# A change to a kernel

A Trainium2 kernel in raw Bass. Each change is traced through the code before it is run; then its result is given, and at the end why.

## The inputs

From the reference program:

~~~python
D_MODEL = 1024
BATCH = 1
SEQ = 512
DEPTH = 1
DEC_BATCH = 8
DEC_SEQ = 8
PAST_LEN = 1024
PAGE_SIZE = 128
N_META = 16
HEAD_DIM = 64
N_HEADS = D_MODEL // 128
N_KV = N_HEADS // 4
Q_PER_KV = N_HEADS // N_KV
WINDOW = 128
ATT_BLOCK = 128
GLA_HEADS = 4
GLA_DK = D_MODEL // 2
GLA_DV = D_MODEL
GLA_HK = GLA_DK // GLA_HEADS
GLA_HV = GLA_DV // GLA_HEADS
GLA_RANK = 16
GLA_TAU = 16.0
GLA_CHUNK = 64
N_GROUPS = 4
EXP_PER_GROUP = 8
N_EXPERTS = N_GROUPS * EXP_PER_GROUP
TOP_K = 2
D_EXPERT = D_MODEL // 4
DN_ALPHA = (2.0 * DEPTH) ** 0.25
DN_BETA = (8.0 * DEPTH) ** -0.25
EPS = 1e-5
IN_WIDTHS = (N_HEADS * HEAD_DIM, N_KV * HEAD_DIM, N_KV * HEAD_DIM, GLA_DK, GLA_DK, GLA_DV, GLA_RANK, GLA_DV, 2 * D_MODEL)
kernel_name = "hybrid_swa_gla_hmoe_decoder_step"
~~~

The reference program's inputs, by name, type and shape:

~~~text
x_prompt: float32 [1, 512, 1024]
x_sample: float32 [8, 8, 1024]
state_swa_k: float32 [1, 8, 128, 2, 64]
state_swa_v: float32 [1, 8, 128, 2, 64]
state_gla: float32 [1, 8, 4, 128, 256]
meta_tokens: float32 [16, 1024]
ln_emb_g: float32 [1024]
ln_emb_b: float32 [1024]
w_in: float32 [1, 1024, 5904]
b_gate: float32 [1, 2048]
attn_sink: float32 [1, 8]
w_alpha2: float32 [1, 16, 512]
b_alpha: float32 [1, 512]
gla_norm_g: float32 [1, 1024]
w_attn_br: float32 [1, 512, 1024]
w_gla_br: float32 [1, 1024, 1024]
w_out: float32 [1, 1024, 1024]
ln1_g: float32 [1, 1024]
ln1_b: float32 [1, 1024]
w_router_group: float32 [1, 1024, 4]
b_router_group: float32 [1, 4]
w_router_expert: float32 [1, 1024, 32]
b_router_expert: float32 [1, 32]
w_exp_gate: float32 [1, 32, 1024, 256]
w_exp_up: float32 [1, 32, 1024, 256]
w_exp_down: float32 [1, 32, 256, 1024]
ln2_g: float32 [1, 1024]
ln2_b: float32 [1, 1024]
~~~

## The kernel

This version passes the check below. Parts that the changes do not touch are left out, as marked.

~~~python
import concourse.bass as bass
from concourse import mybir
from contextlib import ExitStack
P = 128
D = 1024
KC = D // P
SEQ, NB_S, T_S, N_META = 512, 8, 8, 16
NS = NB_S * T_S
TQ = SEQ + NS
T = TQ + N_META
TILES = 5
# ... lines 12 to 17 stand in the diff
CH = 64
NCH = SEQ // CH
RANK = 16
N_EXP, N_GRP, EPG, F = 32, 4, 8, 256
EPS = 1e-5
ALPHA = 2.0 ** 0.25
C_Q, C_K, C_V, C_GQ, C_GK, C_GV, C_GA, C_GR, C_GATE = 0, 512, 640, 768, 1280, 1792, 2816, 2832, 3856
MAX_PAIRS = 33
# ... lines 26 to 32 stand in the diff
RING = 4
SLOT = KC * 256
PLACE = [0, 1, 2, 4, 3, 5]
OUT_PLACE = [0, 1, 2, 3]
CONST = {}
# ... lines 38 to 41 left out
    CONST[_n] = (_at, _w)
    _at += _w
CONST_W = _at
# ... lines 45 to 49 left out
VEC_W = _at
UNITS = [("p", j, pair) for j in range(4) for pair in range(4)] + [("s", bg, kv) for bg in range(2) for kv in range(2)]
BETWEEN = [(x, i) for x in (2, 3) for i in range(TILES)]
SU_ORDER = (0, 2, 1, 3)
def beside_states(g):
# ... lines 55 to 69 stand in the diff
    o += [(("v", i), "V") for i in range(TILES)]
    o += [(("gq", g, x), "V") for g in range(GH) for x in range(2)]
    o += [(("gk", g, x), "V") for g in range(GH) for x in range(2)]
    o += [(("gv", 0, i), "V") for i in range(TILES)]
    o += [(("ktok", 0), "V"), (("ktok", 1), "V")]
# ... lines 75 to 120 left out
def layout():
    at = {}
# ... lines 123 to 126 left out
        at[n] = top
        top += -(-w * 4 // 32) * 32
    at["end"] = top
    def inside(base, items):
        x = at[base]
        for n, w in items:
            at[n] = x
            x += -(-w * 4 // 32) * 32
        return x
# ... lines 136 to 152 left out
    at["wd0"], at["wd1"], at["wd2"] = mid + 2 * GU, mid + 2 * GU + DN, mid + 4 * GU - DN
    at["wgu2"] = mid + 2 * GU + 2 * DN
    at["wd2"] = at["wgu2"] + GU
    assert at["wd2"] + DN <= at["yaT"]
    at["wgu3"], at["wd3"], at["wd4"] = at["ring"], at["ring"] + GU, at["ring"] + GU + DN
# ... lines 158 to 171 stand in the diff
    ALU, ACT, AX = mybir.AluOpType, mybir.ActivationFunctionType, mybir.AxisListType
    ORDER = job_order()
    INDEX = {k: n for n, (k, _) in enumerate(ORDER)}
    DRAINER = dict(ORDER)
# ... lines 176 to 180 left out
    LAST_USE = weight_chunks()
    CHUNKS = [n for n, _ in LAST_USE]
    AT = layout()
    ctx = ExitStack()
    with ctx:
        arena_base = -(-nc.sbuf_base // 32) * 32
        ctx.enter_context(nc.sbuf_tensor("arena", [P, AT["end"] // 4], f32))
# ... lines 188 to 201 left out
        def sem(name):
            return ctx.enter_context(nc.semaphore(name))
        const = sb("const", [P, CONST_W])
# ... lines 205 to 209 left out
        ident, tri, ones = cst("ident"), cst("tri"), cst("ones")
        bias = cst("bias").rearrange("p (h k c) -> p h k c", h=4, k=2)
        sbias = cst("sbias").rearrange("p (k c) -> p k c", k=2)
# ... lines 213 to 215 left out
        ring = sb("ring", [P, RING + 2, SLOT])
        hx = sb("osb", [P, KC, T])
        ring_r = rounded("ring", [P, RING + 2, SLOT])
# ... lines 219 to 230 left out
        qT, kT, v, vm = sb("qT", [P, 4, SEQ]), sb("kT", [P, T]), sb("v", [P, TILES, P]), sb("vm", [P, P])
# ... lines 232 to 241 left out
        h1 = sb("h1", [P, TILES, D])
# ... lines 243 to 250 left out
        wgu = [[sb(f"wgu{2 * n + a}", [P, 2, KC, F]) for a in range(2)] for n in range(NSLOT)]
        wd = [[sb(f"wd{2 * n + a}", [P, 2, D]) for a in range(2)] for n in range(NSLOT)]
        Xg, XT, Yt = sb("Xg", [P, NX, D]), sb("XT", [P, KC, P]), sb("Yt", [P, NY, D])
        sil, act_, aT = sb("sil", [P, F]), sb("act", [P, F]), sb("aT", [P, 2, P])
        rowhot, onepair = sb("rowhot", [P, 10, P]), sb("onepair", [P, 10, 3, COLS])
        tbi = ctx.enter_context(nc.sbuf_tensor("tbi", [P, 4, COLS], i32))
        tbw = ctx.enter_context(nc.sbuf_tensor("tbw", [P, COLS], f32))
        w2 = ctx.enter_context(nc.sbuf_tensor("w2", [RANK, GH * HK], f32))
        Pv, Ut = [sb(f"Pv{n}", [P, D]) for n in range(NP)], sb("Ut", [P, D])
        z_stat = small[:, 204:212]
        lst = ctx.enter_context(nc.sbuf_tensor("lst", [1, 132], i32))
        idx = ctx.enter_context(nc.sbuf_tensor("idx", [P, 4, 2], i32))
# ... lines 263 to 279 left out
        def bank(key):
            return psum[INDEX[key] % NBANK]
        h_d = nc.dram_tensor("h_spill", [TILES * P, D], f32, kind="Internal").ap()
        h1_d = nc.dram_tensor("h1_rows", [TQ, D], f32, kind="Internal").ap()
        y_d = nc.dram_tensor("first_rows", [TQ, D], f32, kind="Internal").ap()
        w2_in = sem("w2_in")
# ... lines 286 to 291 stand in the diff
        ln_in = sem("ln_in")
        wchunk = [sem(f"wchunk{n}") for n in range(RING)]
        psum_full = sem("psum_full")
        act_drained = sem("act_drained")
# ... lines 296 to 303 left out
        h_split = sem("h_split")
        h_split2 = sem("h_split2")
# ... lines 306 to 339 left out
        h1_stored = sem("h1_stored")
# ... lines 341 to 343 left out
        h1_normal = sem("h1_normal")
        pool_held = sem("pool_held")
        hot_ready = sem("hot_ready")
        tb_ready = sem("tb_ready")
# ... lines 348 to 353 stand in the diff
        gathered = [sem(f"gathered{n}") for n in range(NX)]
        y_sent = [sem(f"y_sent{n}") for n in range(NY)]
        idx_ready = sem("idx_ready")
        x_scaled, dn_half = sem("x_scaled"), sem("dn_half")
# ... lines 358 to 364 left out
        prev_in = [sem(f"prev_in{n}") for n in range(NP)]
# ... lines 366 to 371 left out
        def wait_inputs(eng):
            for i in range(TILES):
                eng.wait_ge(x_in[i], 32 if i == TILES - 1 else 16)
        def wait_full(eng, key):
            eng.wait_ge(psum_full, INDEX[key] + 1)
        def chunk_parts(n):
            slot = ring[:, PLACE[CHUNKS.index(n) % RING], :]
            w_in = A["w_in"][0].rearrange("(k p) n -> p k n", p=P)
            place = slot.rearrange("p (k n) -> p k n", n=256)
# ... lines 381 to 387 stand in the diff
            cols = {"kv": C_K, "gq": C_GQ, "gk": C_GK, "gv": C_GV, "gatesA": C_GATE, "gatesB": C_GATE + D}
            name = n if n == "kv" else n[:-1]
            if name == "gr":
                return place, [(place[:, :, P * i:P * i + P], w_in[:, :, C_GR + P * (y + 4 * i):C_GR + P * (y + 4 * i) + P])
# ... lines 392 to 394 left out
            if name == "brB":
                return place, [(place, A["w_gla_br"][0].rearrange("(k p) n -> p k n", p=P)[:, :, x:x + 256])]
            wa = A["w_attn_br"][0].rearrange("(v t p) n -> v p t n", v=2, p=HD)
            return place[:, 0:4, :], [(place[HD * kv:HD * kv + HD, 0:4, :], wa[kv][:, :, x:x + 256]) for kv in range(2)]
        def chunk(n):
# ... lines 400 to 411 stand in the diff
        def use(g, n):
            return (g % n, g // n) if isinstance(g, int) else (FIXED % n, g + (FIXED // n - FIXED))
        def x_place(g):
            return (g % NX, g // NX) if isinstance(g, int) else (FIXED % NX, g + (FIXED // NX - FIXED))
# ... lines 416 to 419 left out
        def wait_previous(eng, g):
            n, k = prev_place(g)
            eng.wait_ge(prev_in[n], k * 16)
# ... lines 423 to 426 left out
        def wo_parts(x, kc):
            at, i, c = OUT_PLACE[2 * x + kc // 4], kc // 4, slice(kc % 4 * 512, kc % 4 * 512 + 512)
            return wo_hi[x][:, i, c], ring_r[:, at, c]
        def wait_chunk(eng, n):
            c = CHUNKS.index(n)
            total = sum(len(chunk_parts(m)[1]) for k, m in enumerate(CHUNKS[:c + 1]) if k % RING == c % RING)
            eng.wait_ge(wchunk[c % RING], 16 * total)
        @block.sync
        def _(sp):
            def wo_half_in(x):
                w = A["w_out"][0].rearrange("(k p) n -> p k n", p=P)[:, :, 512 * x:512 * x + 512]
                for i in range(2):
                    sp.dma_start(wo_places[x][i].rearrange("p (k n) -> p k n", n=512), w[:, 4 * i:4 * i + 4, :])\
                      .then_inc(wo_in[x], 16)
            sp.dma_start(const[:, 0:384], A["const"][:, 0:384]).then_inc(const_in, 16)
# ... lines 442 to 449 stand in the diff
                for place, src in chunk_parts(n)[1]:
                    sp.dma_start(place, src).then_inc(wchunk[c % RING], 16)
                if n == "q1":
                    sp.dma_start(const[:, 384:CONST_W], A["const"][:, 384:CONST_W]).then_inc(tables_in, 16)
            wait_full(sp, ("gB", 7, 1))
# ... lines 455 to 464 stand in the diff
            def expert(g, a):
                return slice(g + 16 * a, g + 16 * a + 1)
            wait_full(sp, ("bB", 7, 1))
            sp.wait_ge(h_back, 16 * TILES)
            gate_up_in(expert(0, 0), 0, 0)
            wait_full(sp, ("mix", 0, TILES - 1))
            gate_up_in(expert(0, 1), 0, 1)
            wait_full(sp, ("mix", 1, TILES - 1))
# ... lines 473 to 478 left out
            wait_full(sp, ("rt", TILES - 1))
            sp.wait_ge(gathered[0], 16)
            gate_up_in(expert(2, 0), 2, 0)
            down_in(expert(2, 0), 2, 0)
            gate_up_in(expert(2, 1), 2, 1)
            down_in(expert(2, 1), 2, 1)
# ... lines 485 to 492 stand in the diff
                for a in range(2):
                    down_in(experts[a], n, a)
            for g in range(NSLOT, FIXED):
                pair_gate_up_in(g, [expert(g, a) for a in range(2)])
# ... lines 497 to 499 left out
            sp.wait_ge(list_ready, 1)
# ... lines 501 to 506 left out
            sp.wait_ge(rows_out, pairs * 32)
            sp.sem_inc(all_stored, 1)
        @block.gpsimd
        def _(pool):
# ... lines 511 to 514 left out
            for i in range(TILES):
                cols = slice(i * P, i * P + ROWS_ALL[i])
                pool.wait_ge(h_hi2, i + 1)
                pool.tensor_tensor(hT_lo[:, 4:8, cols], hx[:, 4:8, cols], hT_hi[:, 4:8, cols], ALU.subtract)\
                    .then_inc(h_split2, 1)
            pool.dma_start(wrt[:, :, 0:4], A["w_router_group"][0].rearrange("(k p) n -> p k n", p=P)).then_inc(wrt_in, 16)
            pool.dma_start(wrt[:, :, 4:36], A["w_router_expert"][0].rearrange("(k p) n -> p k n", p=P)).then_inc(wrt_in, 16)
            for b in range(2):
                k, vv = (("state_swa_k", 5), ("state_swa_v", 6))[b]
                s_in = A[k][0]
                pool.dma_start(O[vv][0][:, 0:WINDOW - T_S], s_in[:, T_S:WINDOW]).then_inc(out_done, 16)
                OUTS[0] += 1
            pool.dma_start(y_d[0:SEQ, :], A["x_prompt"][0]).then_inc(y_set, 16)
            pool.dma_start(y_d[SEQ:TQ, :], A["x_sample"].rearrange("b t d -> (b t) d")).then_inc(y_set, 16)
            wait_job(pool, ("v", 4))
            pool.dma_start(vm[0:N_META, :], v[NS:NS + N_META, 4, :]).then_inc(rows_moved, 16)
            for b in range(8):
                pool.dma_start(vn[0:T_S, b, :], v[b * T_S:b * T_S + T_S, 4, :]).then_inc(rows_moved, 16)
# ... lines 533 to 562 left out
            for i in range(TILES):
                pool.dma_start(h1[0:ROWS[i], i, :], h_d[i * P:i * P + ROWS[i], :]).then_inc(h_back, 16)
            for i in range(TILES):
                pool.wait_ge(h1_ready, i + 1)
                pool.dma_start(h1_d[i * P:i * P + ROWS[i], :], h1[0:ROWS[i], i, :]).then_inc(h1_stored, 16)
            pool.dma_start(lng, A["ln2_g"][0].partition_broadcast(P)).then_inc(ln_in, 16)
            pool.dma_start(lnb, A["ln2_b"][0].partition_broadcast(P)).then_inc(ln_in, 16)
            pool.wait_ge(h1_stored, 16 * TILES)
            pool.wait_ge(y_set, 32)
            pool.wait_ge(tb_ready, 1)
            def hold(g):
                if not isinstance(g, int):
                    pool.sem_inc(pool_held, 1)
            def gather(g, rows):
                n, _ = x_place(g)
                pool.indirect_dma_start(out=Xg[:, n, :], out_offset=None, in_=h1_d[:, :],
                                        in_offset=bass.IndirectOffsetOnAxis(ap=rows, axis=0),
                                        bounds_check=TQ - 1, oob_is_err=False).then_inc(gathered[n], 16)
            def send(g, rows):
                n, _ = y_place(g)
                pool.wait_ge(y_rows, g + 1)
                hold(g)
                pool.indirect_dma_start(out=y_d[:, :], out_offset=bass.IndirectOffsetOnAxis(ap=rows, axis=0),
                                        in_=Yt[:, n, :], in_offset=None,
                                        bounds_check=TQ - 1, oob_is_err=False).then_inc(y_sent[n], 16)
            def previous(g, rows):
                n, k = y_place(g - 1) if isinstance(g, int) else (FIXED % NY, g + (FIXED // NY - FIXED - 1))
                pool.wait_ge(y_sent[n], k * 16 + 16)
                hold(g)
                n, k = prev_place(g)
                pool.indirect_dma_start(out=Pv[n], out_offset=None, in_=y_d[:, :],
                                        in_offset=bass.IndirectOffsetOnAxis(ap=rows, axis=0),
                                        bounds_check=TQ - 1, oob_is_err=False).then_inc(prev_in[n], 16)
            def finish(g, prompt, sample):
# ... lines 597 to 603 left out
                pool.indirect_dma_start(out=O[0][0], out_offset=bass.IndirectOffsetOnAxis(ap=prompt, axis=0), in_=rows,
                                        in_offset=None, bounds_check=SEQ - 1, oob_is_err=False).then_inc(rows_out, 16)
# ... lines 606 to 610 left out
            for g in range(FIXED):
                send(g, tbi[:, 1, g:g + 1])
                if g + NX <= FIXED:
                    gather(g + NX, tbi[:, 0, g + NX:g + NX + 1])
                if g == 0:
# ... lines 616 to 622 stand in the diff
                n, k = x_place(g)
# ... lines 624 to 640 stand in the diff
        @block.scalar
        def _(act):
            chain = [0]
            def link(ins):
# ... lines 645 to 647 left out
            for i in range(TILES):
                if i < 4:
                    act.dma_start(h[:, i, :], A["x_prompt"][0, i * P:i * P + P, :]).then_inc(x_in[i], 16)
                else:
                    act.dma_start(h[0:NS, i, :], A["x_sample"].rearrange("b t d -> (b t) d")).then_inc(x_in[i], 16)
                    act.dma_start(h[NS:NS + N_META, i, :], A["meta_tokens"]).then_inc(x_in[i], 16)
            def drain(key, out, in_, **kw):
                func = kw.pop("func", ACT.Copy)
                wait_full(act, key)
                act.activation(out, in_, func, **kw).then_inc(act_drained, 1)
            def std(n, i):
                act.wait_ge(ln_var, (i + 2) // 2 if n == 0 else 3 + i + 1)
                act.activation(rstd[:, 5 + i:6 + i], rstd[:, i:i + 1], ACT.Sqrt).then_inc(ln_std, 1)
            def sums(i):
                r = ROWS_ALL[i]
# ... lines 663 to 683 stand in the diff
                cols = slice(i * P, i * P + r)
                wait_full(act, ("hT", i, 0))
                for k in range(4):
                    ins = act.activation(hx[:, k, cols], bank(("hT", i, 0))[:, k * P:k * P + r], ACT.Identity,
                                         scale=vc("embg")[:, k:k + 1], bias=vc("embb")[:, k:k + 1])
# ... lines 689 to 719 stand in the diff
                act.activation(em[:, g, 0:8], dt_[:, b, 31:512:64], ACT.Exp, scale=1 / 16.0)
                link(act.activation(em[:, g, 8:9], dt_[:, b, TQ + 7:TQ + 8], ACT.Exp, scale=1 / 16.0))
                act.activation(den[:, b, :], dx[:, b, :], ACT.Exp, scale=-1 / 16.0)
                act.activation(dt_[:, b, :], dx[:, b, :], ACT.Exp, scale=1 / 16.0).then_inc(exp_ready, 1)
            def logs(pair):
                for g in pair:
# ... lines 726 to 728 left out
                    for x in range(2):
                        key = ("la", g, x)
                        wait_full(act, key)
                        act.activation(dx[:, b, x * HA:x * HA + HA], bank(key)[:, 0:HA], ACT.Identity,
                                       bias=vc("balpha")[:, g:g + 1]).then_inc(act_drained, 1)
# ... lines 734 to 736 left out
                link(ins)
                for g in pair:
                    ins = act.activation(dt_[:, g % 2, :], dt_[:, g % 2, :], ACT.Exp, scale=-1.0)
                link(ins)
# ... lines 741 to 753 stand in the diff
                drain(("k", x), kT[:, x * HA:x * HA + HA], bank(("k", x))[:, 0:HA])
            exps(2)
            exps(3)
            for n in ("gq1", "gk0", "gk1", "gv0", "gv2"):
                high(n)
            for x in range(2):
                drain(("kbT", x), kbT[:, 4 * x:4 * x + 4, :], bank(("kbT", x))[:, :].rearrange("p (k c) -> p k c", k=4))
            high("gv3")
            n = len(UNITS)
            for u in range(n + 2):
                if u < n:
# ... lines 765 to 767 left out
                    if kind == "p":
                        lo = 0 if a else WINDOW - N_META
# ... lines 770 to 778 left out
                if 0 <= w < n:
# ... lines 780 to 784 left out
                    if kind == "p" and a:
                        act.activation(pt, bk, ACT.Copy).then_inc(act_drained, 1)
                    elif kind == "p":
                        act.activation(pt[0:N_META, 0:3:2], bk[0:N_META, 0:3:2], ACT.Copy)
                        act.activation(pt[:, 1:4:2], bk[:, 1:4:2], ACT.Copy).then_inc(act_drained, 1)
                    else:
                        act.activation(pt[0:T_S, 1], bk[0:T_S, 1], ACT.Copy)
                        act.activation(pt[:, 0], bk[:, 0], ACT.Copy).then_inc(act_drained, 1)
# ... lines 793 to 805 left out
            def output_gate(t):
                for x in range(2):
                    drain(("gr", t, x), sg[:, t, x * HQ:x * HQ + HQ], bank(("gr", t, x))[:, 0:HQ], func=ACT.Silu)
            for g in range(GH):
                if g >= 2:
                    act.wait_ge(kes_ready, g - 1)
                drain(("keT", g, 0), kem[:, g % 2, 0:4, :], bank(("keT", g, 0))[:, :].rearrange("p (k c) -> p k c", k=4))
                r = ROWS_ALL[4]
                drain(("keT", g, 1), kem[0:r, g % 2, 4, :], bank(("keT", g, 1))[0:r, 0:P])
                if g == 0:
                    act.activation(lo_r, hT_lo[:, 0:5, :], ACT.Copy)
                    act.activation(lo_ln, hT_lo[:, 5:8, :], ACT.Copy).then_inc(lo_moved, 1)
# ... lines 818 to 823 left out
                for i in range(5):
                    key = ("go", g, i) if i < 4 else ("gso", g)
                    r = ROWS[i]
                    drain(key, osb[0:r, i, g * HV:g * HV + HV], bank(key)[0:r, 0:HV])
# ... lines 828 to 837 left out
            for i in range(TILES):
                cols = slice(i * P, i * P + ROWS[i])
                wait_job(act, ("yT", i, 1))
                act.activation(yg_hi[:, :, cols], sg[:, :, cols], ACT.Copy).then_inc(yg_high, 1)
            act.wait_ge(sp_out, 16 * GH)
            act.wait_ge(s0_out, 16 * GH)
            act.activation(ya_hi, yaT, ACT.Copy).then_inc(ya_high, 1)
            for y in range(4):
                if y:
                    high(f"gatesB{y}")
                for name, dst, o in (("gA", sgA, 0), ("gB", sgB, 8)):
                    for n in range(4):
# ... lines 850 to 852 left out
                        drain((name, m, x), dst[:, n, :], bank((name, m, x))[:, 0:HQ], func=ACT.Sigmoid,
                              bias=vc("bgate")[:, o + m:o + m + 1])
# ... lines 855 to 857 left out
            def out_high(x):
                act.wait_ge(wo_in[x], 32)
                for i in range(2):
                    act.activation(wo_hi[x][:, i, :], wo_places[x][i], ACT.Copy).then_inc(wo_high, 1)
            def mixed_high(i):
                cols = slice(i * P, i * P + ROWS[i])
                act.activation(mix_hi[:, :, cols], mixT[:, :, cols], ACT.Copy).then_inc(mix_high, 1)
# ... lines 865 to 875 left out
            for i in range(TILES + 1):
                if i:
                    r = ROWS[i - 1]
                    for x in range(2 if i < TILES else 0):
                        drain(("h1T", i - 1, x), h1T[:, 4 * x:4 * x + 4, (i - 1) * P:(i - 1) * P + r],
# ... lines 881 to 893 left out
            def drain_xt(g):
# ... lines 895 to 898 left out
                act.activation(xv, xv, ACT.Copy, scale=ALPHA / 2).then_inc(x_scaled, 1)
# ... lines 900 to 905 left out
            def drain_at(g):
                act.wait_ge(at_full, g + 1)
                act.activation(aT, psum[4][:, 0:F].rearrange("p (k c) -> p k c", k=2), ACT.Copy).then_inc(at_done, 1)
# ... lines 909 to 911 left out
            def squares(g):
                step(act.activation(epsc[:, 1:2], epsc[:, 0:1], ACT.Sqrt), g, 1)
                act.wait_ge(z_sum, g)
                for x in range(2):
                    step(act.activation(last_bank[:, :], Pv[prev_place(g)[0]][:, 512 * x:512 * x + 512], ACT.Square, bias=z_stat[:, 0:1],
                                        accum_out=z_stat[:, 1 + x:2 + x]), g, 2 + x)
                step(act.activation(z_stat[:, 4:5], z_stat[:, 1:2], ACT.Identity, scale=1.0 / D, bias=epsc[:, 0:1]), g, 4)
                act.activation(z_stat[:, 5:6], z_stat[:, 2:3], ACT.Sqrt, scale=1.0 / D, bias=z_stat[:, 4:5]).then_inc(z_sq, 1)
                step(act.activation(epsc[:, 1:2], epsc[:, 0:1], ACT.Silu), g, 5)
# ... lines 921 to 940 left out
        def _(dve):
# ... lines 942 to 951 left out
            def normalise(n, buf, i, r):
                dve.wait_ge(ln_std, (i + 2) // 2 if n == 0 else 3 + i + 1)
                link(dve.reciprocal(rstd[0:r, i:i + 1], rstd[0:r, 5 + i:6 + i]))
                return dve.tensor_scalar(buf[0:r, i, :], buf[0:r, i, :], mv[0:r, i, 0:1], rstd[0:r, i:i + 1],
                                         ALU.subtract, ALU.mult)
            def drain(key, out, in_):
                wait_full(dve, key)
                dve.tensor_copy(out, in_).then_inc(dve_drained, 1)
# ... lines 960 to 966 left out
            def measured(i):
                dve.wait_ge(x_in[i], 32 if i == TILES - 1 else 16)
                for x in range(2):
                    half_statistics(h, i, ROWS_ALL[i], x)
# ... lines 971 to 983 stand in the diff
                wait_full(dve, ("hT", i, 1))
                cols = slice(i * P, i * P + r)
                for k in range(4):
# ... lines 987 to 1008 stand in the diff
                dve.wait_ge(log_ready, g + 1)
                link(dve.scalar_tensor_tensor(dx[:, b, :], dx[:, b, :], 0.0, dt_[:, b, :], ALU.min, ALU.subtract))
                link(dve.tensor_tensor_scan(dt_[:, b, :], cst("scan"), dx[:, b, :], 0.0, ALU.mult, ALU.add))
                bp = dt_[:, b, 0:SEQ].rearrange("p (c t) -> p c t", t=CH)
# ... lines 1013 to 1038 left out
            for i in range(TILES):
                r = ROWS_ALL[i]
                drain(("v", i), v[0:r, i, :], bank(("v", i))[0:r, 0:P])
# ... lines 1042 to 1059 left out
            def gla_values(x, tiles):
                for i in tiles:
                    r = ROWS_ALL[i]
                    drain(("gv", x, i), gv[0:r, i, 256 * x:256 * x + 256], bank(("gv", x, i))[0:r, 0:256])
            gla_values(0, range(TILES))
            drain(("ktok", 0), ktok[:, 0, :], bank(("ktok", 0))[:, 0:P])
            drain(("ktok", 1), ktok[0:NS, 1, :], bank(("ktok", 1))[0:NS, 0:P])
            low("gv3")
            n = len(UNITS)
            for u in range(n + 3):
                if u < n:
# ... lines 1071 to 1074 left out
                    if kind == "p":
                        lo = 0 if a else WINDOW - N_META
                        sv = S[:, u % 3, :].rearrange("p (k c) -> p k c", k=2)[:, :, lo:256]
                        dve.tensor_tensor(sv, bank(key)[:, :].rearrange("p (k c) -> p k c", k=2)[:, :, lo:256],
                                          bias[:, b, :, lo:256], ALU.add).then_inc(dve_drained, 1)
# ... lines 1080 to 1091 left out
                if 0 <= w < n:
# ... lines 1093 to 1098 left out
                    if kind == "p":
                        lo = 0 if a else WINDOW - N_META
                        sv = S[:, w % 3, :].rearrange("p (k c) -> p k c", k=2)[:, :, lo:256]
                        dve.tensor_tensor(sv, sv, st[:, 12:14].rearrange("p (k c) -> p k c", c=1)
                                          .broadcast_to([P, 2, 256 - lo]), ALU.mult).then_inc(p_norm, 1)
# ... lines 1104 to 1113 left out
                if 0 <= w < n:
                    kind, a, b = UNITS[w]
                    kv = b // 2 if kind == "p" else b
                    rows = slice(HD * kv, HD * kv + HD)
                    src = bank(("o", w))
                    if kind == "p":
                        hl = 2 * (b % 2)
                        drain(("o", w), yaT[rows, hl:hl + 2, a * P:a * P + P],
                              src[rows, 0:2 * P].rearrange("p (x c) -> p x c", x=2))
                    else:
                        dst = yaT[rows, :, SEQ + 32 * a:SEQ + 32 * a + 32].rearrange("p h (b t) -> p b h t", t=T_S)
                        src = src[rows, 0:P].rearrange("p (b h t) -> p b h t", h=4, t=T_S)
# ... lines 1126 to 1133 left out
            for g in range(GH):
# ... lines 1135 to 1141 left out
                dve.tensor_copy(qz[:, :].rearrange("p (b r) -> p b r", r=72)[:, :, 0:T_S],
                                gq[:, g, SEQ:TQ].rearrange("p (b t) -> p b t", t=T_S)).then_inc(kes_ready, 1)
# ... lines 1144 to 1147 left out
                for x in range(2):
                    half = slice(64 * x, 64 * x + 64)
# ... lines 1150 to 1207 left out
            for i in range(TILES):
                cols = slice(i * P, i * P + ROWS[i])
# ... lines 1210 to 1241 left out
            def mixed_low(i):
                cols = slice(i * P, i * P + ROWS[i])
# ... lines 1244 to 1272 left out
            for i in range(TILES):
# ... lines 1274 to 1282 left out
                else:
                    normalise(1, h1, i, r).then_inc(h1_normal, 1)
# ... lines 1285 to 1292 left out
                dve.tensor_tensor(h1[0:r, i, :], h1[0:r, i, :], lnb[0:r, :], ALU.add).then_inc(h1_ready, 1)
# ... lines 1294 to 1320 left out
            dve.tensor_tensor(R["ex"], R["m2"], R["m1"], ALU.subtract).then_inc(rt_exp_in, 1)
# ... lines 1322 to 1338 left out
            dve.tensor_scalar(R["cnt"], bank(key)[:, 0:32], 1.0, 0.5, ALU.max, ALU.subtract).then_inc(dve_drained, 1)
# ... lines 1340 to 1348 left out
            link(dve.scalar_tensor_tensor(v3("V", 32), pos, 63.5, R["nt"].rearrange("p (i e) -> p i e", i=1)
                                          .broadcast_to([P, TILES, 32]), ALU.is_gt, ALU.mult))
            dve.tensor_tensor(v3("V", 32), v3("V", 32), pos, ALU.add).then_inc(dve_drained, 1)
# ... lines 1352 to 1374 left out
                dve.tensor_tensor(rowhot[:, 5 * n:5 * n + 5, :], cst("place").rearrange("p (c n) -> p c n", c=1)
                                  .broadcast_to([P, 5, P]), ten(R["p10"][:, 5 * n:5 * n + 5], P), ALU.is_equal)\
# ... lines 1377 to 1396 left out
            dve.tensor_copy(tbi[:, 2, :], second)
            link(dve.tensor_scalar(prompt, second, float(SEQ), float(2 * PAD_ROW), ALU.is_lt, ALU.mult))
            dve.scalar_tensor_tensor(tbi[:, 3, :], second, -float(SEQ), prompt, ALU.add, ALU.add).then_inc(finish_ready, 1)
            link(dve.tensor_scalar(lst[0:1, 128:129], R["inc"][0:1, 31:32], float(FIXED + 1), None, ALU.add))
# ... lines 1401 to 1409 stand in the diff
            def drain_xt(g):
                dve.wait_ge(xt_full, g + 1)
                dve.tensor_copy(XT[:, 4:8, :], psum[1][:, :].rearrange("p (k c) -> p k c", k=4)).then_inc(xt_dve, 1)
            def gate(g):
# ... lines 1414 to 1427 left out
            def added(g):
# ... lines 1429 to 1434 left out
                dve.tensor_scalar(z_stat[:, 0:1], z_stat[:, 3:4], -1.0 / D, None, ALU.mult).then_inc(z_sum, 1)
            def normal(g):
                dve.wait_ge(rows_out, g * 32)
                dve.wait_ge(z_sum, g)
                dve.scalar_tensor_tensor(Ut, Pv[prev_place(g)[0]], z_stat[:, 0:1], lng, ALU.add, ALU.mult).then_inc(u_done, 1)
                dve.wait_ge(z_sq, g)
                dve.reciprocal(z_stat[:, 6:7], z_stat[:, 5:6]).then_inc(z_rstd, 1)
                dve.wait_ge(z_rstd, g)
                dve.wait_ge(u_done, g)
                dve.scalar_tensor_tensor(Ut, Ut, z_stat[:, 6:7], lnb, ALU.mult, ALU.add).then_inc(z_ready, 1)
            drain_xt(0)
            gate(0)
            drain_xt(1)
            dve.wait_ge(ln_in, 96)
            for g in range(FIXED):
                if g + 1 < FIXED:
                    gate(g + 1)
                if g + 2 <= FIXED:
                    drain_xt(g + 2)
                if g > 1:
                    added(g - 1)
# ... lines 1456 to 1461 left out
            with dve.Fori(FIXED, pairs) as g:
# ... lines 1463 to 1465 left out
                dve.wait_ge(w_ready, g + (1 - FIXED))
# ... lines 1467 to 1471 left out
        def _(pe):
# ... lines 1473 to 1485 left out
            def feature_job(key, w, cols, lo, n):
                bk = open_bank(key)
                m = cols.stop - cols.start
                for kc in range(KC):
                    ins = split_product(bk[0:m, 0:n], (w[0][:, kc, cols], w[1][:, kc, cols]),
                                        (hT_hi[:, kc, lo:lo + n], phase["lo"](kc)[:, lo:lo + n]), kc == 0, kc == KC - 1)
                full(ins)
# ... lines 1493 to 1501 left out
            def turn(i):
                r = ROWS_ALL[i]
                pe.wait_ge(xn_ready, i + 1)
                for x in range(2):
                    bk = open_bank(("hT", i, x))
                    for k in range(4):
                        c = (4 * x + k) * P
# ... lines 1509 to 1544 stand in the diff
            w = parts("kv")
            for x in range(2):
                feature_job(("k", x), w, slice(0, P), x * HA, HA)
            for i in range(TILES):
# ... lines 1549 to 1591 left out
            def turn(u):
                kind, a, b = UNITS[u]
                pe.wait_ge(p_norm, u + 1)
                bk = open_bank(("pT", u))
                if kind == "p":
                    for kv in range(2):
                        c = kv * 256
                        if a:
                            pe.transpose(bk[:, c:c + P], S[:, u % 3, c:c + P], ident[:, :])
                        else:
                            pe.transpose(bk[0:N_META, c:c + P], S[:, u % 3, c + P - N_META:c + P], ident[:, :])
                        ins = pe.transpose(bk[:, c + P:c + 256], S[:, u % 3, c + P:c + 256], ident[:, :])
                else:
                    pe.transpose(bk[:, 0:P], S[:, u % 3, 0:P], ident[:, :])
                    ins = pe.transpose(bk[0:T_S, P:2 * P], S[:, u % 3, P:P + T_S], ident[:, :])
                full(ins)
            def values(u):
# ... lines 1609 to 1611 left out
                kv = b // 2 if kind == "p" else b
                rows = bk[HD * kv:HD * kv + HD, :]
                cols = slice(HD * kv, HD * kv + HD)
# ... lines 1615 to 1649 left out
            for g in range(GH):
# ... lines 1651 to 1665 left out
                for c in range(-1, NCH):
# ... lines 1667 to 1676 left out
                    if n >= 0:
                        _, t, x = beside_states(g)[n]
# ... lines 1679 to 1748 left out
            def mix_job(x, i):
                bk = open_bank(("mix", x, i))
                r = ROWS[i]
                cols = slice(i * P, i * P + r)
# ... lines 1753 to 1818 left out
            def gate_up(g):
                n, k = use(g, NSLOT)
                bk = psum[2 + use(g, 2)[0]]
                pe.wait_ge(xt_act, g + 1)
# ... lines 1823 to 1828 stand in the diff
                                        start=(kc == 0), stop=(kc == KC - 1))
                ins.then_inc(gu_full[n], 1)
            def turn_a(g):
                pe.wait_ge(act_done, g + 1)
# ... lines 1833 to 1867 left out
def constants():
# ... lines 1869 to 1893 left out
    for kv in range(2):
# ... lines 1895 to 1908 left out
    at = np.arange(64)
    row = 32 * (at // 32) + 4 * (at % 8) + at // 8 % 4
    place = np.zeros(P)
    place[row], place[64 + row] = at, 64 + at
    put("place", np.tile(place, (P, 1)))
# ... lines 1914 to 1950 left out
    A = {n: nc.dram_tensor(f"in_{n}", a.shape, _mybir.dt.from_np(a.dtype), kind="ExternalInput").ap()
         for n, a in arrays.items()}
# ... lines 1953 to 1957 left out
~~~

## The check

Each version is built for the chip and then run in the instruction-level simulator with its race detector on. The run must end, and the outputs must be finite and agree with the reference within bounds. A version can fail by a data race, a semaphore race, a deadlock, NaN or inf, wrong values, a read of memory that it has not written, or a refusal by the build. The simulator fills memory that was never written with NaN and refuses most reads of bytes that still belong to an earlier tile. The race detector takes semaphore waits and drains, with what follows from them, as order. Queue order serves between TensorE's matmuls and transposes, except in the row-tile case below; on another engine it does not order a compute instruction's write after an earlier compute instruction's read, whatever the distance. It also counts as data races, when nothing orders them, two engines on one PSUM bank and 32-partition quadrant, reads included; two matmuls from different row tiles of one tiling mode into one bank and quadrant; and two Pool instructions in which different Q7 cores both read or both write the same 16 partitions, the cores being counted from each operand's start partition. A wait on an engine's compute instruction covers its earlier compute instructions. Most reads of SBUF or PSUM bytes last written under another tensor's name are refused, padding included.

## Change 1, to the kernel above

~~~diff
--- before.py
+++ after.py
@@ -12,6 +12,8 @@
 ROWS = [P, P, P, P, NS]
 ROWS_ALL = [P, P, P, P, NS + N_META]
 HQ = TQ // 2
+Q0 = 256
+Q_COLS = [(0, Q0), (Q0, TQ - Q0)]
 HA = T // 2
 HEADS, N_KV, HD, WINDOW = 8, 2, 64, 128
 GH, HK, HV = 4, 128, 256
@@ -26,7 +28,7 @@
 FIXED = 15
 NSLOT = 3
 COLS = MAX_PAIRS + 1
-NX, NY, NP = 3, 1, 2
+NX, NY, NP = 4, 1, 2
 ROUND = 12582912.0
 PAD_ROW = 4096
 NBANK = 8
@@ -55,15 +57,16 @@
     return [("gr", t, x) for t in (g - 1, g + 3) for x in range(2)] if g else [("gv", 1, i) for i in range(TILES)]
 def job_order():
     o = []
-    for i in range(TILES):
-        o += [(("hT", i, 0), "A"), (("hT", i, 1), "V")]
-        if i == 2:
-            o.append((("q", 0, 0), "A"))
-    o += [(("q", t, x), "A") for t, x in ((1, 0), (0, 1), (1, 1))]
+    def turned(i):
+        return [(("hT", i, 0), "A"), (("hT", i, 1), "V")]
+    def queries(jobs):
+        return [(("q", t, x), "A") for t, x in jobs]
+    o += turned(0) + turned(1) + queries([(0, 0)]) + turned(2) + queries([(1, 0)]) + turned(3) + turned(4)
+    o += queries([(2, 0), (3, 0)])
     o += [(("ga", x), "V") for x in range(2)]
     for g in (0, 1):
         o += [(("la", g, x), "A") for x in range(2)]
-    o += [(("q", t, x), "A") for t in (2, 3) for x in range(2)]
+    o += queries([(t, 1) for t in range(4)])
     for g in (2, 3):
         o += [(("la", g, x), "A") for x in range(2)]
     o += [(("k", x), "A") for x in range(2)]
@@ -158,14 +161,16 @@
     assert at["wd4"] + DN <= mid
     at["wgu4"], at["onepair"] = at["osb"], at["osb"] + GU
     assert at["onepair"] + 4 * 10 * 3 * COLS <= at["R"]
-    inside("h1", [("Xg", NX * D), ("Yt", NY * D), ("Pv1", D)])
+    inside("h1", [("Xg", NX * D), ("Yt", NY * D)])
     at["wgu5"], at["wd5"] = at["h1T"], at["h1T"] + GU
     assert at["wd5"] + DN <= top
     inside("yaT", [("sil", F), ("act", F), ("aT", F), ("Ut", D)])
-    at["XT"] = at["rowhot"] = at["const"] + 4 * CONST["bias"][0]
-    assert at["XT"] % 32 == 0 and at["rowhot"] + 4 * 10 * P <= at["const"] + 4 * CONST["cmask"][0]
+    at["rowhot"] = at["const"] + 4 * CONST["bias"][0]
+    at["Pv1"] = at["const"] + 4 * CONST["tri"][0]
+    at["XT"] = at["Pv1"] + 4 * D
     at["Pv0"] = at["XT"] + 4 * KC * P
-    assert at["Pv0"] + 4 * D <= at["const"] + 4 * CONST["sbias"][0]
+    assert at["XT"] >= at["rowhot"] and at["XT"] % 32 == 0 and at["rowhot"] + 4 * 10 * P <= at["const"] + 4 * CONST["cmask"][0]
+    assert at["Pv0"] + 4 * D <= at["const"] + 4 * CONST["bmask"][0]
     return at
 def decoder_kernel(nc, A, O):
     f32, i32 = mybir.dt.float32, mybir.dt.int32
@@ -286,6 +291,7 @@
         h_scaled = sem("h_scaled")
         xn_ready = sem("xn_ready")
         wrt_in = sem("wrt_in")
+        q_in, q_high, q_split = sem("q_in"), sem("q_high"), sem("q_split")
         x_in = [sem(f"x_in{i}") for i in range(TILES)]
         const_in = sem("const_in")
         tables_in = sem("tables_in")
@@ -348,6 +354,7 @@
         ids_ready = sem("ids_ready")
         list_ready = sem("list_ready")
         wg_in = [sem(f"wg_in{n}") for n in range(NSLOT)]
+        wg_in2 = [sem(f"wg_in2{n}") for n in range(NSLOT)]
         wd_in = [sem(f"wd_in{n}") for n in range(NSLOT)]
         gu_full = [sem(f"gu_full{n}") for n in range(NSLOT)]
         dn_full = [sem(f"dn_full{n}") for n in range(NSLOT)]
@@ -381,7 +388,8 @@
             y = int(n[-1]) if n[-1].isdigit() else 0
             x = 256 * y
             if n[0] == "q":
-                return place, [(place, A["w_q"].rearrange("(k p) n -> p k n", p=P)[:, :, x:x + 256])]
+                src = A["w_q"].rearrange("(k p) n -> p k n", p=P)[:, :, x:x + 256]
+                return place, [(place, src)] if x else [(place[:, :, P:], src[:, :, P:])]
             if n == "ga":
                 place = slot[:, 0:KC * RANK].rearrange("p (k n) -> p k n", n=RANK)
                 return place, [(place, w_in[:, :, C_GA:C_GA + RANK])]
@@ -400,12 +408,19 @@
             return chunk_parts(n)[0]
         def flat(n):
             w = KC * RANK if n == "ga" else 4 * 256 if n[:3] == "brA" else SLOT
-            c, high = PLACE[CHUNKS.index(n) % RING], PLACE[RING + CHUNKS.index(n) % 2]
+            c, high = PLACE[CHUNKS.index(n) % RING], PLACE[RING + (1 if n == "q0" else CHUNKS.index(n) % 2)]
+            if n == "ga":
+                return ring[:, c, 0:w], ring_r[:, c, 0:w], ring_r[:, c, w:2 * w]
             return ring[:, c, 0:w], ring_r[:, c, 0:w], ring_r[:, high, 0:w]
         def parts(n):
             w = RANK if n == "ga" else 256
             _, low, high = flat(n)
             return [ap.rearrange("p (k n) -> p k n", n=w) for ap in (high, low)]
+        def first_queries():
+            lo, hi = (ring_r[:, PLACE[0], :], ring_r[:, PLACE[RING + 1], :])
+            return [ap.rearrange("p (k n) -> p k n", n=256)[:, :, 0:P] for ap in (chunk("q0").rearrange("p k n -> p (k n)"), lo, hi)]
+        def second_queries():
+            return [ap.rearrange("p (k n) -> p k n", n=256)[:, :, P:] for ap in flat("q0")]
         def wait_split(eng, n):
             eng.wait_ge(w_split, CHUNKS.index(n) + 1)
         wo_places = [[ring[:, OUT_PLACE[2 * x + i], :] for i in range(2)] for x in range(2)]
@@ -442,8 +457,11 @@
             sp.dma_start(vec, A["vec"]).then_inc(const_in, 16)
             for c, n in enumerate(CHUNKS):
                 if c == 0:
+                    sp.wait_ge(x_in[0], 16)
+                    sp.dma_start(chunk("q0")[:, :, 0:P], A["w_q"].rearrange("(k p) n -> p k n", p=P)[:, :, 0:P])\
+                      .then_inc(q_in, 16)
                     sp.wait_ge(x_in[2], 16)
-                if c == 2:
+                if c == 1:
                     wait_inputs(sp)
                 if c >= RING:
                     wait_full(sp, LAST_USE[c - RING][1])
@@ -455,10 +473,14 @@
             wo_half_in(0)
             wait_full(sp, ("bA", 7, 1))
             wo_half_in(1)
+            def gate_up_part(e, n, a, part):
+                kcs = slice(4 * part, 4 * part + 4)
+                for half, w in enumerate(("w_exp_gate", "w_exp_up")):
+                    src = A[w][0][e, :, :].rearrange("e (p k) f -> p (e k) f", p=P)[:, kcs, :]
+                    sp.dma_start(wgu[n][a][:, half, kcs], src).then_inc((wg_in if part == 0 else wg_in2)[n], 16)
             def gate_up_in(e, n, a):
-                for half, w in enumerate(("w_exp_gate", "w_exp_up")):
-                    sp.dma_start(wgu[n][a][:, half], A[w][0][e, :, :].rearrange("e (p k) f -> p (e k) f", p=P))\
-                      .then_inc(wg_in[n], 16)
+                for part in range(2):
+                    gate_up_part(e, n, a, part)
             def down_in(e, n, a):
                 sp.dma_start(wd[n][a][:, :, :], A["w_exp_down"][0][e, :, :].rearrange("e (p k) n -> p (e k) n", p=P))\
                   .then_inc(wd_in[n], 16)
@@ -485,8 +507,9 @@
             def pair_gate_up_in(g, experts):
                 n, k = use(g, NSLOT)
                 sp.wait_ge(gu_full[n], k)
-                for a in range(2):
-                    gate_up_in(experts[a], n, a)
+                for part in range(2):
+                    for a in range(2):
+                        gate_up_part(experts[a], n, a, part)
             def pair_down_in(g, experts):
                 n, k = use(g, NSLOT)
                 sp.wait_ge(dn_full[n], k)
@@ -616,7 +639,8 @@
                     pool.wait_ge(finish_ready, 1)
                 if g:
                     finish(g - 1, tbi[:, 2, g - 1:g], tbi[:, 3, g - 1:g])
-                previous(g + 1, tbi[:, 2, g + 1:g + 2])
+                if g + 1 < FIXED:
+                    previous(g + 1, tbi[:, 2, g + 1:g + 2])
             finish(FIXED - 1, tbi[:, 2, FIXED - 1:FIXED], tbi[:, 3, FIXED - 1:FIXED])
             pairs = pool.value_load(lst[0:1, 128:129], min_val=FIXED + 1, max_val=MAX_PAIRS)
             with pool.Fori(FIXED, pairs) as g:
@@ -624,17 +648,17 @@
                 pool.wait_ge(gathered[n], k * 16 + 16)
                 wait_y_free(pool, g)
                 hold(g)
-                wait_previous(pool, g)
-                hold(g)
                 pool.wait_ge(rows_out, g * 32)
                 hold(g)
                 pool.tensor_copy(idx[:, :, :], tbi[:, :, bass.ds(g, 2)]).then_inc(idx_ready, 1)
                 pool.wait_ge(idx_ready, g + (1 - FIXED))
                 hold(g)
+                previous(g, idx[:, 2, 0:1])
                 send(g, idx[:, 1, 0:1])
                 gather(g + 1, idx[:, 0, 1:2])
                 finish(g, idx[:, 2, 0:1], idx[:, 3, 0:1])
-                previous(g + 1, idx[:, 2, 1:2])
+                wait_previous(pool, g)
+                hold(g)
             pool.wait_ge(out_done, 16 * OUTS[0])
             pool.wait_ge(sp_out, 16 * GH)
             pool.wait_ge(s0_out, 16 * GH)
@@ -663,21 +687,26 @@
                 act.wait_ge(x_in[i], 32 if i == TILES - 1 else 16)
                 link(act.activation(gq_flat[0:r, 0:D], h[0:r, i, :], ACT.Copy, accum_out=mv[0:r, i, 1:2]))
                 link(act.activation(mv[0:r, i, 0:1], mv[0:r, i, 1:2], ACT.Copy, scale=-1.0 / D))
+            def squares(i):
+                r = ROWS_ALL[i]
                 link(act.activation(gq_flat[0:r, 0:D], h[0:r, i, :], ACT.Square, bias=mv[0:r, i, 0:1],
                                     accum_out=mv[0:r, i, 1:2]))
                 act.wait_ge(eps_set, 1)
                 act.activation(rstd[0:r, 5 + i:6 + i], mv[0:r, i, 1:2], ACT.Sqrt, scale=1.0 / D, bias=epsc[0:r, 0:1])\
                    .then_inc(ln_sum, 1)
+            sums(1)
             std(0, 0)
-            sums(1)
-            std(0, 2)
+            squares(1)
+            act.wait_ge(q_in, 16)
+            src, _, dst = first_queries()
+            act.activation(dst, src, ACT.Copy).then_inc(q_high, 1)
             act.wait_ge(const_in, 16 * 2)
             def high(n):
                 k = CHUNKS.index(n)
                 wait_chunk(act, n)
-                if k >= 2:
-                    wait_full(act, dict(LAST_USE)[CHUNKS[k - 2]])
-                src, _, dst = flat(n)
+                if k >= 3:
+                    wait_full(act, dict(LAST_USE)["q0" if n == "kv" else CHUNKS[k - 2]])
+                src, _, dst = flat(n) if k else second_queries()
                 act.activation(dst, src, ACT.Copy).then_inc(w_hi, 1)
             def turned(i):
                 r = ROWS_ALL[i]
@@ -689,31 +718,40 @@
                 ins.then_inc(act_drained, 1)
                 wait_job(act, ("hT", i, 0))
                 act.activation(hT_hi[:, 0:4, cols], hx[:, 0:4, cols], ACT.Copy).then_inc(h_hi, 1)
+            def turned_rest(i):
+                cols = slice(i * P, i * P + ROWS_ALL[i])
                 wait_job(act, ("hT", i, 1))
                 act.activation(hT_hi[:, 4:8, cols], hx[:, 4:8, cols], ACT.Copy).then_inc(h_hi2, 1)
             def drain_q(t, x):
                 key = ("q", t, x)
                 if x == 0:
-                    drain(key, qT[:, t, 0:HQ], bank(key)[:, 0:HQ], scale=HD ** -0.5)
+                    drain(key, qT[:, t, 0:Q0], bank(key)[:, 0:Q0], scale=HD ** -0.5)
                 else:
                     wait_full(act, key)
-                    act.activation(qT[:, t, HQ:SEQ], bank(key)[:, 0:SEQ - HQ], ACT.Copy, scale=HD ** -0.5)
+                    act.activation(qT[:, t, Q0:SEQ], bank(key)[:, 0:SEQ - Q0], ACT.Copy, scale=HD ** -0.5)
                     act.activation(qs[:, :, t * T_S:t * T_S + T_S],
-                                   bank(key)[:, SEQ - HQ:HQ].rearrange("p (b t) -> p b t", t=T_S), ACT.Copy,
+                                   bank(key)[:, SEQ - Q0:TQ - Q0].rearrange("p (b t) -> p b t", t=T_S), ACT.Copy,
                                    scale=HD ** -0.5).then_inc(act_drained, 1)
             turned(0)
+            turned(1)
+            turned_rest(0)
+            turned_rest(1)
+            sums(3)
+            std(0, 2)
+            squares(3)
             high("q0")
-            turned(1)
-            sums(3)
+            std(0, 4)
+            drain_q(0, 0)
             turned(2)
-            std(0, 4)
+            turned_rest(2)
             high("ga")
-            drain_q(0, 0)
-            turned(3)
-            turned(4)
-            for t, x in ((1, 0), (0, 1), (1, 1)):
-                drain_q(t, x)
             high("q1")
+            drain_q(1, 0)
+            for i in (3, 4):
+                turned(i)
+                turned_rest(i)
+            drain_q(2, 0)
+            drain_q(3, 0)
             def exps(g):
                 b = g % 2
                 act.wait_ge(dec_ready, g + 1)
@@ -741,13 +779,13 @@
                 for g in pair:
                     act.activation(dt_[:, g % 2, :], dt_[:, g % 2, :], ACT.Ln, bias=1.0).then_inc(log_ready, 1)
             logs((0, 1))
+            drain_q(0, 1)
+            drain_q(1, 1)
             high("kv")
-            for x in range(2):
-                drain_q(2, x)
+            drain_q(2, 1)
+            drain_q(3, 1)
             exps(0)
             exps(1)
-            for x in range(2):
-                drain_q(3, x)
             logs((2, 3))
             high("gq0")
             for x in range(2):
@@ -971,13 +1009,11 @@
                 statistics(i, ROWS_ALL[i])
             measured(0)
             normalise(0, h, 0, ROWS_ALL[0]).then_inc(xn_ready, 1)
-            measured(2)
             centred(1).then_inc(xn_ready, 1)
-            normalise(0, h, 2, ROWS_ALL[2]).then_inc(xn_ready, 1)
             dve.wait_ge(const_in, 16 * 2)
             def low(n):
                 dve.wait_ge(w_hi, CHUNKS.index(n) + 1)
-                src, dst, high = flat(n)
+                src, dst, high = flat(n) if n != "q0" else second_queries()
                 dve.tensor_tensor(dst, src, high, ALU.subtract).then_inc(w_split, 1)
             def turned(i):
                 r = ROWS_ALL[i]
@@ -987,22 +1023,33 @@
                     ins = dve.tensor_scalar(hx[:, 4 + k, cols], bank(("hT", i, 1))[:, k * P:k * P + r],
                                             vc("embg")[:, 4 + k:5 + k], vc("embb")[:, 4 + k:5 + k], ALU.mult, ALU.add)
                 ins.then_inc(dve_drained, 1)
+            def turned_rest(i):
+                cols = slice(i * P, i * P + ROWS_ALL[i])
                 dve.wait_ge(h_hi, i + 1)
                 dve.tensor_tensor(hT_lo[:, 0:4, cols], hx[:, 0:4, cols], hT_hi[:, 0:4, cols], ALU.subtract)\
                    .then_inc(h_split, 1)
             turned(0)
+            dve.wait_ge(q_high, 1)
+            src, dst, high = first_queries()
+            dve.tensor_tensor(dst, src, high, ALU.subtract).then_inc(q_split, 1)
             turned(1)
-            turned(2)
-            low("q0")
+            turned_rest(0)
+            turned_rest(1)
+            measured(2)
+            normalise(0, h, 2, ROWS_ALL[2]).then_inc(xn_ready, 1)
             measured(4)
             centred(3).then_inc(xn_ready, 1)
+            low("q0")
             normalise(0, h, 4, ROWS_ALL[4]).then_inc(xn_ready, 1)
-            turned(3)
-            turned(4)
+            turned(2)
+            turned_rest(2)
             low("ga")
+            low("q1")
+            for i in (3, 4):
+                turned(i)
+                turned_rest(i)
             for x in range(2):
                 drain(("ga", x), gaT[0:RANK, x * HA:x * HA + HA], bank(("ga", x))[0:RANK, 0:HA])
-            low("q1")
             dve.wait_ge(tables_in, 16)
             def decay(g):
                 b = g % 2
@@ -1401,9 +1448,6 @@
             key = ("tbw",)
             wait_full(dve, key)
             dve.tensor_copy(tbw[:, :], last_bank[:, 0:COLS])
-            dve.wait_ge(h1_stored, 16 * TILES)
-            for n in range(NP):
-                dve.memset(Pv[n], 0.0)
             dve.tensor_copy(lst[0:1, 0:128], last_bank[0:1, P:2 * P]).then_inc(dve_drained, 1)
             wait_job(dve, key)
             dve.sem_inc(list_ready, 1)
@@ -1509,36 +1553,37 @@
                         ins = pe.transpose(bk[:, k * P:k * P + r], h[0:r, i, c:c + P], ident[0:r, 0:r])
                     full(ins)
             def query_job(t, x):
-                feature_job(("q", t, x), parts(f"q{t // 2}"), slice(t % 2 * P, t % 2 * P + P), x * HQ, HQ)
+                feature_job(("q", t, x), parts(f"q{t // 2}"), slice(t % 2 * P, t % 2 * P + P), *Q_COLS[x])
             def decay_job(g):
                 for x in range(2):
                     bk = open_bank(("la", g, x))
                     full(pe.matmul(bk[:, 0:HA], w2[0:RANK, g * P:g * P + P], gaT[0:RANK, x * HA:x * HA + HA], start=True,
                                    stop=True))
-            for i in range(3):
-                turn(i)
+            def wait_turned(n):
+                pe.wait_ge(h_split, n)
+                pe.wait_ge(h_split2, n)
+            turn(0)
+            turn(1)
+            pe.wait_ge(q_split, 1)
+            wait_turned(2)
+            query_job(0, 0)
+            turn(2)
             wait_split(pe, "q0")
-            pe.wait_ge(h_split, 3)
-            pe.wait_ge(h_split2, 3)
-            query_job(0, 0)
+            query_job(1, 0)
             turn(3)
             turn(4)
-            query_job(1, 0)
-            pe.wait_ge(h_split, 5)
-            pe.wait_ge(h_split2, 5)
-            query_job(0, 1)
-            query_job(1, 1)
-            wait_split(pe, "ga")
+            wait_split(pe, "q1")
+            query_job(2, 0)
+            query_job(3, 0)
+            wait_turned(5)
             for x in range(2):
                 feature_job(("ga", x), parts("ga"), slice(0, RANK), x * HA, HA)
             wait_job(pe, ("ga", 1))
             pe.wait_ge(w2_in, 16)
             decay_job(0)
             decay_job(1)
-            wait_split(pe, "q1")
-            for t in (2, 3):
-                for x in range(2):
-                    query_job(t, x)
+            for t in range(4):
+                query_job(t, 1)
             decay_job(2)
             decay_job(3)
             wait_split(pe, "kv")
@@ -1823,6 +1868,8 @@
                 pe.wait_ge(xt_dve, g + 1)
                 pe.wait_ge(wg_in[n], k * 64 + 64)
                 for kc in range(KC):
+                    if kc == KC // 2:
+                        pe.wait_ge(wg_in2[n], k * 64 + 64)
                     for a in range(2):
                         t = slice(64 * a, 64 * a + 64)
                         ins = pe.matmul(bk[t, :].rearrange("p (h f) -> p h f", h=2), XT[:, kc, t], wgu[n][a][:, :, kc, :],
~~~

### Trace

1. Inventory, in diff order.
 - `Q0=256`, `Q_COLS` (0,256) and (256,320): the query column split.
 - `NX` 3→4: Xg slots and `gathered` semaphores.
 - `job_order`: INDEX, banks (INDEX % 8) and drain counts.
 - `layout`: Pv1 leaves h1 for const at `tri`. XT goes to `tri`+4 KiB and Pv0 to `tri`+8 KiB, and the asserts change.
 - New semaphores q_in, q_high, q_split and wg_in2[3].
 - q0's chunk is loaded in two column halves. `flat` gives ga its own high part, and q0 uses high place RING+1.
 - Sync: q0 first half early, and gate/up weights in kc halves.
 - Pool: `previous(FIXED)` moves into the dynamic loop.
 - ACT, DVE and PE: front-end order, with `turned` split into `turned` and `turned_rest`.
 - DVE: `memset(Pv[n], 0.0)` and its h1_stored wait are removed.
 - PE: a wg_in2 wait at kc 4.

2. Job order. ORDER is hT0 (indices 0,1), hT1 (2,3), q00 (4), hT2 (5,6), q10 (7), hT3 (8,9), hT4 (10,11), q20 (12), q30 (13), ga (14,15), la0/la1 (16-19), q01..q31 (20-23). PE issues turn 0, turn 1, q00, turn 2, q10, turn 3, turn 4, q20, q30, ga, decay 0, decay 1, q(t,1), which is the same. ACT drains hT0, hT1, q00, hT2, q10, hT3, hT4, q20, q30, la (in `logs((0, 1))`), q01, q11, q21, q31, also the same. DVE drains hT0..4 and then ga. The counts agree.

3. Does the front end deadlock? `std(0,0)` needs ln_var 1, which comes from `measured(0)`. `centred(1)` follows `squares(1)`. DVE `turned(0)` is followed by q_high, which ACT raises before its first `turned`. ACT `turned_rest(1)` needs DVE `turned(1)`, and DVE `turned_rest(1)` needs h_hi 2, given by ACT `turned(1)`. `std(0,2)` needs ln_var 2, given by `measured(2)`, which needs nothing from squares(3). `low("q0")` needs `high("q0")`, which stands before `std(0,4)`. `normalise(0,h,4)` needs that std's ln_std 3. PE turn 2 needs xn_ready 3, turn 3 needs 4 and turn 4 needs 5, and all are raised before DVE waits on the matching jobs. There is no cycle.

4. Query inputs. x=0 reads columns 0..255, tiles 0 and 1, and `wait_turned(2)` covers ACT, DVE and Pool parts (h_split and h_split2 imply their highs). x=1 reads 256..575, and `wait_turned(5)` comes before ga. Width 320 fits a 512-word bank. The drain takes 256 prompt columns plus 64 sample columns, which is exact.

5. Ring. The waits in `high` fit CHUNKS = q0, ga, q1, kv: kv (index 3) takes high place RING+1 and waits q0's last job, and gq0 (index 4) waits q1. ga's high is words 128..255 of its own slot, clear of its low at 0..127. q0's halves are disjoint columns: q_in guards the first and wchunk the second. Last jobs q11 and q31 are drained before the ACT waits that need later jobs. `weight_chunks` is left out, so the list itself is not confirmed.

6. Expert weights. Each pair and part is 2 experts × 2 DMAs × 16 = 64, so `k * 64 + 64` is right on both semaphores. PE's second wait comes at kc=4, the first chunk of part 1. Reuse is held by gu_full, raised after kc 7.

7. Xg with four slots. Xg 4D plus Yt D is 5D, exactly h1's TILES·D. Group 15 uses slot 3: integer gathers 3, 7, 11 and 15 give 64, and the dynamic k = 15+(3-15) = 3 waits 64. Slot g is refilled after `send(g)` waits y_rows g+1. The first gathers are in left-out lines. Pool waits h1_stored 80 before gathering, and Yt is computed from gathered rows, so the wait removed from DVE leaves no h1 overwrite open.

8. Pool loop. `previous(15)` waits y_sent ≥ 15·16, the sends 0..14. Before it, rows_out ≥ 15·32 shows finishes 0..14 done, so Pv is free. `wait_previous` at the end closes prev_in before the next trip, and idx is rewritten only after that and the other completions. The number of holds per trip is unchanged.

9. Do the new Pv places collide with live constants? Pv1 begins at `tri`, and its DMA follows `send(0)`'s wait on y_rows, after routing has used rowhot. The asserts bound Pv0 by `bmask`. The const order is left out, so late uses of bytes between `tri` and `bias` cannot be checked.

10. The removed memset: who writes every row of Pv before it is read? The only printed writer left is `previous`, an indirect gather with `bounds_check=TQ - 1, oob_is_err=False`. `squares` reads `Pv[...][:, 512 * x:512 * x + 512]` and `normal` reads all of Pv, both on 128 partitions.

11. Are there rows with no valid index? `finish` sends prompt rows by tbi[:,2] under bound SEQ-1, and tbi[:,3] is `second - SEQ`, plus 8192 when second < 512. A pad row, or a row carrying a token's first contribution, must reach neither output. So its second must lie outside 0..575. The gather bound is 575, so those same rows are out of range for Pv and the gather moves nothing there. y_d being filled with x does not help, since such a row is not fetched.

12. Group 1 is the first reader: `previous(1)` fills only the second-contribution rows of one Pv, and `added(1)` with `squares` reads the whole. The remaining rows hold bytes last written as const (`tri` onward) or rowhot, under other names. Before the change, both Pv tiles were written in full under their own names by the memset. No printed line replaces it. Had the check let the read through, the stale numbers would be finite constants in rows that `finish` drops, unless a large mask squares to inf. Whether a skipped row counts as written the Trainium skill does not say.

13. Weighing. Counts, order, banks and weight halves hold together. The access that loses its full write is the full-width Pv read after a partial gather, met on every schedule at group 1. The forecast is a read of bytes still belonging to const or rowhot. The doubt is that the simulator may count a gather's whole destination as written.

Verdict before the run: it reads memory that it has not written, or goes out of bounds (chance of passing: 45 in 100).

### Result

The version produced NaN or inf.

~~~text
NonfiniteError: dt.float32@Pv0_79_127_set:[[1024, 128], [1, 512]]_acted has 50688 nonfinite elements, 77.34375%
~~~

## Trying a fix

Steps 10 and 12 found it: without `dve.memset(Pv[n], 0.0)`, a gathered `Pv0` keeps stale rows. The message's 50688 values are 99 rows of 512, so 77.34375% of 128 partitions. Both Pv tiles get their initial zeros back.

~~~diff
--- before.py
+++ after.py
@@ -1449,4 +1449,6 @@
             wait_full(dve, key)
             dve.tensor_copy(tbw[:, :], last_bank[:, 0:COLS])
+            for n in range(NP):
+                dve.memset(Pv[n], 0.0)
             dve.tensor_copy(lst[0:1, 0:128], last_bank[0:1, P:2 * P]).then_inc(dve_drained, 1)
             wait_job(dve, key)
~~~

The zeros follow `wait_full(dve, key)` for the table job, after PE's rowhot reads, and precede the XT drains from which the first `previous` descends. Neither tile lies in h1 now, so the `h1_stored` wait stays out. No semaphore count changes. The risk is a constant between `tri` and `bmask` that a left-out line reads late, or a fault in the moved Pool gather that the nonfinite values hid; both look unlikely. Chance of passing: 84 in 100.

The patched version passed the check.

The pass bears out that the missing first fill produced the nonfinite values; the patched version was not run on a chip. The patch cures it by giving every row zeros first, keeps the new places of Pv0 and Pv1, and leaves out the `h1_stored` wait that Pv1's move from h1 made needless. It gives up the memset's removal. That both tiles need zeros was not tested apart. The order through `y_rows` to `previous` rests on left-out lines.

## Why change 1 failed

The deciding rule: a skipped gather row keeps its stale bytes, and a large mask among them squares to inf. The deleted full-width memset filled both tiles. On a chip, skipped rows would hold whatever bytes preceded; `finish` appears meant to drop them, but `added` and the way `second` is built are left out, so harm there stays open.

The trace in hindsight. The forecast was wrong in kind, though steps 10 to 12 reached the real cause.

Step 13 is false in "a read of bytes still belonging to const or rowhot": the full-width read was let through.

That also settles step 13's doubt: the gather's whole destination counted as written. "Group 1 is the first reader" rests on left-out lines, as `prev_place` and the body of `added` are not printed. Steps 5, 7 and 9 also lean on left-out lines. The patched version's pass shows no further fault behind the nonfinite values in this check. The counts in steps 2, 6, 7 and 8 hold on recount.

To carry over. When a change removes a memset from a tile that an indirect gather with `oob_is_err=False` fills, check whether skipped rows are read at full width afterwards. Such rows keep whatever bytes preceded, and a large mask among them can square to inf.
